# A change to a kernel

A Trainium2 kernel in raw Bass. Each change is traced through the code before it is run; then its result is given, and at the end why.

## The inputs

From the reference program:

~~~python
D_MODEL = 1024
BATCH = 1
SEQ = 1024
DEPTH = 1
MEM_LEN = 256
HEAD_DIM = 64
MIX_WIDTH = D_MODEL
DA_WIDTH = MIX_WIDTH // 2
SB_WIDTH = MIX_WIDTH - DA_WIDTH
DA_HEADS = DA_WIDTH // (2 * HEAD_DIM)
DA_V = 2 * HEAD_DIM
SB_HEADS = SB_WIDTH // HEAD_DIM
DA_Q_COLS = DA_HEADS * 2 * HEAD_DIM
DA_K_COLS = DA_HEADS * 2 * HEAD_DIM
DA_V_COLS = DA_HEADS * DA_V
SB_COLS = SB_HEADS * HEAD_DIM
IN_COLS = DA_Q_COLS + DA_K_COLS + DA_V_COLS + 3 * SB_COLS
ROT_DIM = HEAD_DIM // 4
ROPE_THETA = 500000.0
X_HEADS = 4
X_HEAD_DIM = D_MODEL // X_HEADS
D_FF = 4 * D_MODEL
Q_BLOCK = 128
EPS = 1e-6
MIX_WIDTH_2 = D_MODEL
ATTN_WIDTH = MIX_WIDTH_2 // 2
ATTN_Q_HEADS = ATTN_WIDTH // HEAD_DIM
ATTN_KV_HEADS = 2
KV_WIDTH = ATTN_KV_HEADS * HEAD_DIM
WINDOW = 128
ATTN_BLOCK = 128
RWKV_WIDTH = MIX_WIDTH_2 // 4
RWKV_HEADS = RWKV_WIDTH // HEAD_DIM
DECAY_LORA = 64
ICLR_LORA = 64
RWKV_LN_EPS = 64e-5
GLA_VAL_WIDTH = MIX_WIDTH_2 // 4
GLA_HEADS = 4
GLA_KEY_WIDTH = GLA_VAL_WIDTH // 2
def setup_inputs(seed=0):
    out = dict(first_inputs(seed))
    for name, value in second_inputs(seed + 1).items():
        if name != "x":
            out[name + "_2"] = value
    return out
def setup_inputs(seed=0):
    import zlib
    import numpy as np
    out = dict(_drawn_inputs(seed))
    spreads = {}
    factors = {'lambda_k1': 3.172,
     'lambda_q2': 3.367,
     'g_subln': 4.938,
     'g_cross': 8.0,
     'g_mem': 8.0,
     'g_mlp': 3.213,
     'norm_post_2': 4.094,
     'attn_sinks_2': 8.0,
     'rwkv_mu_w_2': 8.0,
     'rwkv_mu_a_2': 3.406,
     'rwkv_w2_2': 2.9,
     'rwkv_a0_2': 7.812,
     'rwkv_k_k_2': 11.116,
     'rwkv_k_a_2': 4.223,
     'rwkv_ln_w_2': 5.723,
     'rwkv_ln_b_2': 36.663,
     'gla_gk_b_2': 4.56,
     'gla_norm_w_2': 7.051}
    for name, (base, spread) in spreads.items():
        noise = np.random.default_rng([zlib.crc32(name.encode()), seed]).standard_normal(out[name].shape)
        drawn = base * np.exp(spread * noise) if base else spread * noise
        out[name] = __import__('jax').numpy.asarray(drawn.astype(out[name].dtype))
    for name, factor in factors.items():
        out[name] = (out[name] * factor).astype(out[name].dtype)
    return out
~~~

## The kernel

This version passes the check below. Parts that the changes do not touch are left out, as marked.

~~~python
import concourse.bass as bass
from concourse import mybir
from concourse.alu_op_type import AluOpType as ALU
from contextlib import ExitStack
import numpy as np
P = 128
D = 1024
T = 1024
KC = D // P
NT = T // P
HALF = 512
MEM = 256
# ... lines 13 to 15 left out
UNITS = 8
CREDIT = 2
PAD = 8
# ... lines 19 to 86 left out
def program(nc, xT_d, memT_d, pos_d, vec_d, const_d, bias_d, lora_d, w_d, out_d):
    F = mybir.dt.float32
    R = mybir.dt.float32r
# ... lines 90 to 93 left out
    with ctx:
# ... lines 95 to 102 left out
        def S(name):
            if name not in sems:
                sems[name] = ctx.enter_context(nc.semaphore(name))
            return sems[name]
        PS = ctx.enter_context(nc.psum_tensor("PS", [P, 8 * HALF], F))
        def bank(b, n=1):
            return PS[:, b * HALF:(b + n) * HALF]
        const = sb("const", [P, NCONST])
        vec = sb("vec", [P, NVEC])
        def cst(name):
            o, n = CONST[name]
            return const[:, o:o + n]
# ... lines 115 to 119 left out
        hT, uT, yT = h_all[:, :, PAD:PAD + T], u_all[:, :, :], y_all[:, :, :]
        NS = 4
        w_raw = sb("w_raw", [P, 2, D])
        w_hi, w_lo = sb("w_hi", [P, 2, D], R), sb("w_lo", [P, 2, D], R)
# ... lines 124 to 128 left out
        arena, arena_r = arena_t[:, :], arena_rt[:, :]
        def U(k, lo=0, hi=T):
            return uT[:, k, PAD + lo:PAD + hi]
        def pair(high, low):
            return lambda k, lo, hi: (high(k, lo, hi), low(k, lo, hi))
        def in_u(k, lo, hi):
            return u_r[:, k, PAD + lo:PAD + hi]
        def in_h(k, lo, hi):
            return h_r[:, k, PAD + lo:PAD + hi]
        def in_y(k, lo, hi):
            return y_r[:, k, lo:hi]
# ... lines 140 to 143 left out
        def high(e, out, x):
            return e.activation(out, x, ACT.Copy)
        def low(e, out, x, hi_part):
            return e.tensor_tensor(out, x, hi_part.bitcast(F), ALU.subtract)
# ... lines 148 to 150 left out
            def take(self, n):
                self.at += n
                assert self.at <= 17472, self.at
                return arena[:, self.at - n:self.at]
        def W(g, k):
            return w_hi[:, g % 2, k * P:(k + 1) * P], w_lo[:, g % 2, k * P:(k + 1) * P]
        w_in = [S("w_in0"), S("w_in1")]
        UNIT_MAIN = 3 * UNITS
# ... lines 159 to 168 stand in the diff
            if what == "next q":
                pool.wait_ge(S("proj_mm"), PROJ * u + 8)
                split_panel(pool, 3 * u + 3, 0, 3 * u + 3, 0)
            else:
# ... lines 173 to 181 stand in the diff
        NB = 6 * HALF
        NATURAL = [(k, h) for k in range(KC) for h in range(2)]
        FIRST_BY_HALF = [(0, 0), (1, 0), (0, 1), (1, 1)] + NATURAL[4:]
        LAST_BY_HALF = NATURAL[:-4] + [(6, 0), (7, 0), (6, 1), (7, 1)]
        NORM_SQUARES = {"mix": [(k, h) for h in range(2) for k in range(KC)], "mem": [(k, 0) for k in range(KC)], "x": NATURAL,
                        "mlp": LAST_BY_HALF, "fin": [(k + KC * x, h) for k, h in LAST_BY_HALF for x in range(2)], "post": LAST_BY_HALF}
        NORM_ADDS = {n: [] if n == "mix" else [(k, h) for k, h in NORM_SQUARES[n] if k % KC] for n in NORM_SQUARES}
        for _h in range(2):
            NORM_ADDS["fin"].insert(NORM_ADDS["fin"].index((2 * KC - 1, _h)) + 1, ("both", _h))
# ... lines 191 to 193 left out
        def norm_at(table, n, item):
            names = list(table)
            return sum(len(table[x]) for x in names[:names.index(n)]) + table[n].index(item) + 1
        def norm_cols(n, h):
            return slice(h * HALF, (h + 1) * HALF) if n != "mem" else slice(0, MEM)
        def norm_square(act, n, k, h, src, scale=1.0):
            act.activation(norm_sq[n](k)[:, norm_cols(n, h)], src, ACT.Square, scale=scale).then_inc(S("norm_sq_ready"), 1)
# ... lines 201 to 213 left out
        def norm_pe(pe, n, h):
            if n == "fin1":
                pe.wait_ge(S("norm_added"), norm_at(NORM_ADDS, "fin", ("both", h)))
                src, at = norm_sq["fin"](0), NB
            elif n == "fin":
                pe.wait_ge(S("norm_added"), norm_at(NORM_ADDS, n, ("both", h)))
                src, at = norm_sq["fin"](KC), 4 * HALF
            else:
                pe.wait_ge(S("norm_added"), norm_at(NORM_ADDS, n, (KC - 1, h)))
                src, at = norm_sq[n](0), NB
            c = norm_cols(n, h)
            pe.matmul(PS[:, at + c.start:at + c.stop], cst("ones"), src[:, c], start=True, stop=True).then_inc(S("norm_summed"), 1)
# ... lines 226 to 231 left out
        def norm_root(act, n, h, rs):
# ... lines 233 to 239 left out
            act.activation(rs[:, c], rs[:, c], ACT.Exp, scale=-0.5).then_inc(S("norm_rstd"), 1)
        def norm_ready(n, h):
            return S("norm_rstd"), norm_at(NORM_ROOTS, n, h)
# ... lines 243 to 245 left out
        def split_from(n):
            names = list(SPLIT_PIECES)
            return sum(SPLIT_PIECES[x] for x in names[:names.index(n)])
        def split_ready(n, pieces=None):
            return S("split_low"), split_from(n) + (SPLIT_PIECES[n] if pieces is None else pieces)
        def wait_split(pe, n, h):
            return lambda k: pe.wait_ge(*split_ready(n, KC * h + k + 1))
        def split_cols(n, h):
            return (0, MEM) if n == "mem" else (h * HALF, (h + 1) * HALF)
        def split_act(act, n, h, src, hi_place, ready, ks=range(KC), shift=None):
            lo, hi = split_cols(n, h)
            for k in ks:
                for sem, v in ready(k):
                    act.wait_ge(sem, v)
                if shift is None:
                    high(act, hi_place(k, lo, hi), src(k, lo, hi)).then_inc(S("split_high"), 1)
                else:
                    act.activation(hi_place(k, lo, hi), src(k, lo, hi), ACT.Identity, bias=shift(k)).then_inc(S("split_high"), 1)
        def split_dve(dve, n, h, src, hi_place, lo_place, norm=None, shift=None, ks=range(KC + 1)):
            lo, hi = split_cols(n, h)
            for k in ks:
                if norm is not None and k < KC:
                    source, gain, rs, name = norm
                    if k == 0:
                        dve.wait_ge(*norm_ready(name, h))
                    dve.scalar_tensor_tensor(src(k, lo, hi), source(k, lo, hi), gain(k), rs[:, lo:hi], ALU.mult, ALU.mult)\
                       .then_inc(S("norm_out"), 1)
                if k >= 1:
                    dve.wait_ge(S("split_high"), split_from(n) + KC * h + k)
                    hi_part = hi_place(k - 1, lo, hi)
                    if shift is None:
                        low(dve, lo_place(k - 1, lo, hi), src(k - 1, lo, hi), hi_part).then_inc(S("split_low"), 1)
                    else:
                        dve.scalar_tensor_tensor(lo_place(k - 1, lo, hi), src(k - 1, lo, hi), shift(k - 1), hi_part.bitcast(F),
                                                 ALU.add, ALU.subtract).then_inc(S("split_low"), 1)
        def in_(t):
            return lambda k, lo, hi: t[:, k, lo:hi]
        def chunk_product(pe, g, b, x, h, width=T, ready=None, order=range(KC), free=None):
            w = min(width, HALF)
            for k in order:
                if ready is not None:
                    ready(k)
                f, m = product(pe, b[:, :w], W(g, k), x(k, h * HALF, h * HALF + w), k == order[0], k == order[-1])
                if k == order[0] and (h == 0 if free is None else free):
                    f.then_inc(S("weight_free"), 1)
            return m
        def panel_product(pe, n, g, banks, evac_from, x, width, ready, order):
            for h in range(max(1, width // HALF)):
                pe.wait_ge(S(n + "_evac"), evac_from + h)
                chunk_product(pe, g, banks[h], x, h, width, ready=ready(h) if ready else None, order=order)\
                    .then_inc(S("gemm_mm"), 1)
        GEMM_FROM = {"wo": 0, "xk": 16, "xv": 24, "xq": 32, "xo": 48, "out2": 64}
        def frees(pieces, q):
# ... lines 299 to 310 stand in the diff
            p, h = pieces[q]
            piece_done(dve, n, q)
            dst = hT[:, p, h * HALF:(h + 1) * HALF]
            dve.tensor_tensor(dst, dst, bank(q % 4), ALU.add).then_inc(S(n + "_evac"), 1)
        def gemm_banks(j, halves):
            return [bank((halves * j + h) % 4) for h in range(halves)]
        def gemm_pe(pe, n, g0, count, x, ready, width=T, order=range(KC)):
            halves = max(1, width // HALF)
            with loop(pe, count // NS) as i:
                for j in range(NS):
                    panel_in(pe, NS * i + (g0 + j))
                    panel_product(pe, n, g0 + j, gemm_banks(j, halves), halves * (NS * i + j) + 1, x, width,
                                  ready if j == 0 else None, order)
        def gemm_evac(e, n, count, width, one, done=0):
            halves = max(1, width // HALF)
            with loop(e, count // NS) as i:
                for j in range(NS):
                    for h in range(halves):
                        e.wait_ge(S("gemm_mm"), halves * (NS * i + j + done) + (GEMM_FROM[n] + h + 1))
                        one(i, j, h, gemm_banks(j, halves)[h][:, :min(width, HALF)])
        ar = Arena()
        raw = ar.take(6 * HALF).rearrange("p (c t) -> p c t", c=6)
# ... lines 333 to 355 left out
        def proj_pe(pe, u, c):
# ... lines 357 to 360 left out
            if what == "ada":
                pe.wait_ge(w_in[1], 48 * u + 16 * (h + 1))
                for k in range(KC):
                    m = pe.matmul(b[:, 0:1], w_raw[:, 1, k * P:(k + 1) * P], cact[:, k:k + 1], start=(k == 0), stop=(k == KC - 1))
            else:
                if h == 0:
                    panel_in(pe, 3 * u + UNIT_PANEL[what])
                m = chunk_product(pe, UNIT_PANEL[what], b, u_mix, h, ready=wait_split(pe, "mix", h) if first else None,
                                  free=(h == 1) if first and what == "k" else None)
            m.then_inc(S("proj_mm"), 1)
        def proj_act(act, u, c):
            act.wait_ge(S("proj_mm"), PROJ * u + c + 1)
            what, h = (FIRST_CHUNKS if isinstance(u, int) else CHUNKS)[c]
            if what == "ada":
                act.activation(ada[:, bass.ds(3 * u + h, 1)] if not isinstance(u, int) else ada[:, 3 * u + h:3 * u + h + 1],
                               bank(c % 2)[:, 0:1], ACT.Copy).then_inc(S("proj_evac"), 1)
# ... lines 377 to 381 left out
        def turn_tiles(pe, b, src, n=4):
# ... lines 383 to 451 left out
        def da_act(act, i):
            act.preload_act_table_set("natural_log_exp_and_others")
            act.wait_ge(S("v_turned"), i + 1)
            act.activation(Vh[:, :, :].rearrange("p t f -> p (t f)"), bank(6, 2), ACT.Copy).then_inc(S("v_ready"), 1)
# ... lines 456 to 463 left out
            def copy_turned(t, rd):
                n = min(4, t + 1 - 4 * rd) * P
                act.wait_ge(S("tr_ready"), 12 * i + rounds(t) + rd + 1)
                act.activation(wgtT[:, 4 * P * rd:4 * P * rd + n], bank(6)[:, :n], ACT.Copy).then_inc(S("tr_copied"), 1)
            def take_o(h):
                act.wait_ge(S("av_ready"), 8 * i + 4 * h + 4)
                act.activation(oT[:, h * HALF:(h + 1) * HALF], bank(7), ACT.Copy).then_inc(S("o_evac"), 1)
# ... lines 471 to 490 left out
            act.activation(osq, bank(6, 2), ACT.Ln, bias=cst("eps"), scale=1.0 / P).then_inc(S("olog_ready"), 1)
            act.wait_ge(S("olog_ready"), i + 2)
            act.activation(osq, osq, ACT.Exp, scale=-0.5).then_inc(S("orstd_ready"), 1)
        def da_dve(dve, i):
            for x, dst in enumerate((qh, kh)):
                src = raw[:, 2 * x:2 * x + 2, :].rearrange("p c t -> p (c t)")
                dve.wait_ge(S("rot_ready"), 2 * i + x + 1)
                dve.tensor_tensor(dst, src, cosT, ALU.mult).then_inc(S("rope_part"), 1)
# ... lines 499 to 549 left out
        def sb_pe(pe, j, last):
# ... lines 551 to 555 left out
            for s in range(SB_N + 2):
# ... lines 557 to 567 left out
                if 1 <= s <= SB_N:
# ... lines 569 to 578 left out
                    if n in SB_CARRY:
                        if n > SB_CARRY[0]:
                            pe.wait_ge(S("sb_decay"), len(SB_CARRY) * j + SB_CARRY.index(n))
# ... lines 582 to 599 left out
        def sb_act(act, j, last):
            act.preload_act_table_set("natural_log_exp_and_others")
            act.wait_ge(S("proj_evac"), PROJ * (j + 4) + 9)
            for dst, c in ((qh, 0), (kh, 2)):
                act.activation(dst, raw[:, c:c + 2, :].rearrange("p c t -> p (c t)"), ACT.Copy).then_inc(S("sb_qkv"), 1)
            act.wait_ge(S("v_turned"), j + 5)
            act.activation(Vh[:, :, :].rearrange("p t f -> p (t f)"), bank(6, 2), ACT.Copy).then_inc(S("sb_qkv"), 1)
# ... lines 607 to 609 left out
            for s in range(SB_N + 1):
                if s < SB_N:
# ... lines 612 to 616 left out
                    act.activation(sb_cols(ab, s), sb_cols(ab, s), ACT.Exp, scale=-1.0).then_inc(S("sb_exp"), 1)
                    act.wait_ge(S("sb_exp"), SB_N * j + s + 1)
                    act.activation(sb_cols(ab, s), sb_cols(ab, s), ACT.Ln, bias=1.0).then_inc(S("sb_ln"), 1)
                if s >= 1:
# ... lines 621 to 626 left out
                    if n in SB_CARRY:
# ... lines 628 to 631 left out
                        act.activation(Eb[:, n % 2, :hi - lo], bank(7)[:, :hi - lo], ACT.Exp, scale=-1.0).then_inc(S("sb_decay"), 1)
# ... lines 633 to 635 left out
            act.activation(yT[:, bass.ds(j + 4, 1), :].rearrange("p o t -> p (o t)") if not isinstance(j, int) else yT[:, j + 4, :],
                           acc, ACT.Copy).then_inc(S("sb_y_ready"), 1)
        def sb_dve(dve, j):
            for s in range(SB_N + 2):
                if s < SB_N:
                    kb, lo, hi, diag = sb_item(s)
                    dve.wait_ge(S("sb_ln"), SB_N * j + s + 1)
                    if s >= 2:
                        n = s - 2
                        dve.wait_ge(S("sb_e"), SB_N * j + n + 1)
                        if n in SB_CARRY:
                            dve.wait_ge(S("sb_total"), len(SB_CARRY) * j + SB_CARRY.index(n) + 1)
                    soft = dve.scalar_tensor_tensor(sb_cols(sp, s), sb_z(s), 0.0, sb_cols(ab, s), ALU.max, ALU.add)
                    if diag:
                        soft.then_inc(S("sb_soft"), 1)
                        dve.wait_ge(S("sb_soft"), len(SB_DIAG) * j + SB_DIAG.index(s) + 1)
                        d = sp[:, s % 2, :, :P]
                        dve.tensor_tensor(d, d, cst("sb_strict").unsqueeze(1).broadcast_to([P, 2, P]), ALU.mult).then_inc(S("sb_sp"), 1)
# ... lines 654 to 668 left out
        def sb_pool(pool, j, last):
            pool.wait_ge(S("sb_qkv"), 3 * j + 1)
            pool.sem_inc(S("sb_acc_zero"), 1)
# ... lines 672 to 676 left out
        mraw = ar.take(KC * MEM).rearrange("p (k t) -> p k t", k=KC)
        mT = ar.take(KC * MEM).rearrange("p (k t) -> p k t", k=KC)
        mem_split_high, mem_split_low = (in_(arena_r[:, x * KC * MEM:(x + 1) * KC * MEM].rearrange("p (k t) -> p k t", k=KC))
                                         for x in range(2))
        mem_split = pair(mem_split_high, mem_split_low)
        m_rs, x_rs = ar.take(MEM), pos_f
        KcT = ar.take(KC * MEM).rearrange("p (k t) -> p k t", k=KC)
        Vc = ar.take(2 * D).rearrange("p (t f) -> p t f", t=2)
        VcT = arena[:, ar.at:ar.at + KC * MEM].rearrange("p (k t) -> p k t", k=KC)
        qcT = ar.take(KC * T).rearrange("p (k t) -> p k t", k=KC)
# ... lines 687 to 715 stand in the diff
                        for q in range(2):
                            m = pe.transpose(bank(2 + t % 2)[:, (2 * kt + q) * P:(2 * kt + q + 1) * P],
                                             Px[:, t % 2, q, kt * P:(kt + 1) * P], cst("ident"))
                    m.then_inc(S("x_turned"), 1)
# ... lines 720 to 743 stand in the diff
                        act.activation(Px[:, s % 2, q, :], bank(s % 2)[:, q * MEM:(q + 1) * MEM], ACT.Exp,
                                       bias=nm[:, 2 * s + q:2 * s + q + 1], accum_out=el[:, 2 * s + q:2 * s + q + 1])\
# ... lines 746 to 752 stand in the diff
                    dve.wait_ge(S("x_scores"), 4 * i + s + 1)
                    dve.reduce_max(nm[:, 2 * s:2 * s + 2], bank(s % 2).rearrange("p (q t) -> p q t", q=2), AX,
                                   negate=True).then_inc(S("x_nmax"), 1)
                if 1 <= s <= 4:
                    t = s - 1
                    dve.wait_ge(S("x_exp"), 8 * i + 2 * t + 2)
                    dve.reciprocal(er[:, 2 * t:2 * t + 2], el[:, 2 * t:2 * t + 2]).then_inc(S("x_recip"), 1)
                    dve.wait_ge(S("x_recip"), 4 * i + t + 1)
# ... lines 761 to 772 stand in the diff
        rl = [t[:, x * HALF:(x + 1) * HALF] for t in (ar.take(T), pos_f) for x in range(2)]
        ul_r = arena_r[:, 0:KC * T].rearrange("p (k t) -> p k t", k=KC)
        hid_r = arena_r[:, KC * T:2 * KC * T].rearrange("p (k t) -> p k t", k=KC)
        f_rs = arena[:, 2 * KC * T:2 * KC * T + T]
        norm_sq["mlp"] = norm_sq["post"] = lambda k: hid[:, k, :]
        norm_sq["fin"] = lambda k: ul[:, KC - 1 - k, :] if k < KC else U(k - KC)
        u_mlp = pair(in_u, lambda k, lo, hi: ul_r[:, k, lo:hi])
        x_hid = pair(in_y, lambda k, lo, hi: hid_r[:, k, lo:hi])
        DOWN_LAST = LAST_BY_HALF
        def down_pieces(g):
            return DOWN_LAST if isinstance(g, int) and g == 3 else NATURAL
        def mlp_pe(pe, g, after={}):
            pieces = FIRST_BY_HALF + [(KC + p, h) for p, h in down_pieces(g)]
            for q in range(32):
                p, h = pieces[q]
                if min(x for x in range(32) if pieces[x][0] == p) == q:
# ... lines 789 to 793 left out
                ready = None
                if isinstance(g, int) and g == 0 and p < 2:
                    ready = wait_split(pe, "mlp", h)
                if q in (16, 17):
                    ready = lambda k, h=h: pe.wait_ge(S("hid_split"), 16 * g + FIRST_BY_HALF.index((k, h)) + 1)
                chunk_product(pe, p, bank(q % 4), u_mlp if q < 16 else x_hid, h, ready=ready, free=frees(pieces, q)).then_inc(S("mlp_mm"), 1)
                for n, part in after.get(q, ()):
                    norm_pe(pe, n, part)
        def mlp_act(act, g):
            for q in range(17):
# ... lines 804 to 808 left out
                if q >= 1:
# ... lines 810 to 812 left out
                    high(act, y_r[:, c, cols], hid[:, c, cols]).then_inc(S("hid_high"), 1)
        def mlp_dve(dve, g):
            for q in range(17):
# ... lines 816 to 819 left out
                if q >= 1:
# ... lines 821 to 823 left out
                    low(dve, hid_r[:, c, cols], hid[:, c, cols], y_r[:, c, cols]).then_inc(S("hid_split"), 1)
# ... lines 825 to 834 left out
        def p2_pe(pe, q):
# ... lines 836 to 841 left out
            m = chunk_product(pe, G2 + p, bank(P2_BANK[q]), u_two, h, ready=wait_split(pe, "u2", h) if p < 2 else None,
                              free=frees(P2_PIECES, q))
# ... lines 844 to 859 left out
        def p2_act(act, q):
# ... lines 861 to 863 left out
            func, scale = ACT.Copy, 1.0
            if p < 4:
                dst, scale = aq[:, p, cols], 0.125
# ... lines 867 to 870 left out
            elif p == 6:
                dst, scale = gq[:, cols], 32 ** -0.5
# ... lines 873 to 886 left out
            act.activation(dst, b, func, scale=scale).then_inc(S("p2_evac"), 1)
# ... lines 888 to 899 left out
        def swa_pe(pe):
# ... lines 901 to 905 left out
            for s in range(18):
                if s < 16:
# ... lines 908 to 910 left out
                    for c in range(2):
                        for par in range(2):
                            r = slice(64 * par, 64 * par + 64)
                            src = ak if par == g else akx
# ... lines 915 to 930 left out
                if 1 <= s <= 16:
# ... lines 932 to 935 left out
                    else:
                        pe.wait_ge(S("v_copied"), 5)
# ... lines 938 to 942 left out
        def swa_act(act):
            act.wait_ge(S("v_turned"), V_WINDOW)
            act.activation(av.rearrange("p t f -> p (t f)"), bank(4, 2), ACT.Copy).then_inc(S("v_copied"), 1)
            for s in range(17):
# ... lines 947 to 957 left out
                if s >= 1:
# ... lines 959 to 961 left out
                    act.activation(pTw[:, lo // P:2, :, :].rearrange("p k h q -> p (k h q)"), bank(4 + lo // P, 2 - lo // P),
                                   ACT.Copy).then_inc(S("sw_tcopied"), 1)
# ... lines 964 to 1011 left out
        def gla_pe(pe, between):
# ... lines 1013 to 1029 left out
            for l in range(LEVELS):
# ... lines 1031 to 1045 left out
                if l == 0:
                    pe.wait_ge(S("v_copied"), 9)
# ... lines 1048 to 1076 left out
        def gla_act(act, between):
            act.dma_start(g_lora, lora_d[:, T:T + 256]).then_inc(S("glora_in"), 16)
            act.wait_ge(S("v_turned"), V_LINEAR)
            for x in range(2):
                for h in range(2):
                    act.activation(gv[:, 4 * h:4 * h + 4, x * P:(x + 1) * P], bank(4 + 2 * x + h).rearrange("p (t f) -> p t f", t=4),
                                   ACT.Copy).then_inc(S("v_copied"), 1)
            act.wait_ge(S("glora_in"), 16)
            high(act, gl_hi, g_lora).then_inc(S("small_high"), 1)
            act.wait_ge(S("gl_down"), 1)
            act.activation(gt, PS[0:16, 0:T], ACT.Copy).then_inc(S("gl_down_taken"), 1)
# ... lines 1088 to 1093 left out
            act.activation(gtmp, gtmp, ACT.Exp, scale=-1.0).then_inc(S("gl_soft"), 1)
            act.wait_ge(S("gl_soft"), 3)
            act.activation(gtmp, gtmp, ACT.Ln, bias=1.0).then_inc(S("gl_soft"), 1)
            for l in range(1, LEVELS + 1):
                if l < LEVELS:
                    act.wait_ge(S("gl_diff"), l)
                    act.activation(lv[:, l % 2, :], lv[:, l % 2, :], ACT.Exp, scale=1.0 / 16).then_inc(S("gl_exp"), 1)
# ... lines 1101 to 1103 left out
            act.activation(g_k, g_k, ACT.Exp, scale=1.0 / 16).then_inc(S("gl_end_exp"), 1)
            act.activation(g_q, gb, ACT.Exp, scale=1.0 / 16).then_inc(S("gl_end_exp"), 1)
            act.activation(elast.unsqueeze(2), last_of, ACT.Exp, scale=1.0 / 16).then_inc(S("gl_end_exp"), 1)
            act.wait_ge(S("gl_kt"), 1)
            act.activation(gkt, bank(4, 2).rearrange("p (c f) -> p c f", c=CH), ACT.Copy).then_inc(S("gl_kt_taken"), 1)
# ... lines 1109 to 1113 left out
            for hp in range(2):
# ... lines 1115 to 1117 left out
                act.activation(gsq[:, hp, :], bank(4, 2), ACT.Ln, bias=cst("eps5"), scale=1.0 / 64).then_inc(S("gl_log"), 1)
                act.wait_ge(S("gl_log"), hp + 1)
                act.activation(gsq[:, hp, :], gsq[:, hp, :], ACT.Exp, scale=-0.5).then_inc(S("gl_rstd"), 1)
        def gla_dve(dve, between):
            dve.memset(rkv[:, :, 0:PAD], 0.0).then_inc(S("rkv_pad"), 1)
            dve.wait_ge(S("small_high"), SMALL_GK)
            low(dve, gl_lo, g_lora, gl_hi).then_inc(S("small_low"), 1)
# ... lines 1125 to 1151 left out
            for l in range(LEVELS):
                if 1 <= l < LEVELS - 1:
                    diff(l + 1)
                for half in range(2):
# ... lines 1156 to 1158 left out
                    for h in range(4):
                        dst = gA[:, h, 4 * half:4 * half + 4, :]
                        src = bank(h).rearrange("p (c t) -> p c t", c=4)
                        if l == 0:
                            dve.tensor_tensor(dst, src, cst("ident").unsqueeze(1).broadcast_to([P, 4, P]), ALU.mult)\
                               .then_inc(S("gl_taken"), 1)
                        else:
                            o = CONST["level"][0] + (l - 1) * P
                            mask = const[:, o:o + P].bitcast(I32).unsqueeze(1).broadcast_to([P, 4, P])
                            dve.copy_predicated(dst, mask, src).then_inc(S("gl_taken"), 1)
# ... lines 1169 to 1229 left out
        class Pair:
# ... lines 1231 to 1244 left out
            def bank(self, b, n=1):
                return bank(4 * self.p + b, n)
            def two(self, b, part):
# ... lines 1248 to 1286 left out
        def rw_pre_act(act):
            for h in range(2):
                act.wait_ge(S("lora_mm"), h + 1)
                act.activation(lt[0:64, h * HALF:(h + 1) * HALF], bank(h)[0:64, :], ACT.Tanh).then_inc(S("lora_out"), 1)
                act.activation(lt[64:128, h * HALF:(h + 1) * HALF], bank(h)[64:128, :], ACT.Copy).then_inc(S("lora_out"), 1)
        def rw_pre_dve(dve):
# ... lines 1293 to 1298 left out
            for x in range(6):
                if x >= 2:
                    dve.wait_ge(S("rkv_mixed"), x - 1)
                dve.tensor_tensor(mixd[x % 2], rkv[:, x, PAD - 1:PAD + T - 1], rkv[:, x, PAD:], ALU.subtract).then_inc(S("rkv_diff"), 1)
# ... lines 1303 to 1648 left out
        def y3_act(act, n):
# ... lines 1650 to 1652 left out
            high(act, in_h(k, lo, hi), yT[:, k, lo:hi]).then_inc(S("split_high"), 1)
        def y3_dve(dve, n):
            k, lo, hi = Y3[n]
            dve.wait_ge(S("split_high"), split_from("y3") + n + 1)
            low(dve, in_y(k, lo, hi), yT[:, k, lo:hi], in_h(k, lo, hi)).then_inc(S("split_low"), 1)
        def y3_ready(pe, h):
            return lambda k: pe.wait_ge(*split_ready("y3", max(n for n in range(len(Y3)) if Y3[n][0] == k and Y3[n][1] <= h * HALF) + 1))
# ... lines 1660 to 1666 left out
        def _(sync):
# ... lines 1668 to 1670 left out
            def load_panel(g, x):
                sync.dma_start(w_raw[:, x, :], w_d[bass.ds(g, 1), :, :].rearrange("o p n -> p (o n)")).then_inc(w_in[x], 16)
            with loop(sync, UNITS) as u:
                for s in range(3):
                    sync.wait_ge(S("w_split"), 3 * u + (s + CREDIT))
# ... lines 1676 to 1678 left out
            sync.wait_ge(S("w_split"), UNIT_MAIN + CREDIT)
# ... lines 1680 to 1682 left out
            with loop(sync, LATER // 2 - 1) as i:
                for x in range(2):
                    sync.wait_ge(S("w_split"), 2 * i + (UNIT_MAIN + CREDIT + x + 1))
# ... lines 1686 to 1692 left out
        def _(dve):
# ... lines 1694 to 1710 left out
            dve.tensor_scalar(ang, posf, cst("inv_freq"), None, ALU.mult).then_inc(S("ang_step"), 1)
# ... lines 1712 to 1734 left out
            dve.sem_inc(S("wo_evac"), 4)
            for h in range(2):
                split_dve(dve, "y1", h, in_(yT), in_u, in_y)
# ... lines 1738 to 1741 left out
            def add_wo(q):
                piece_add(dve, "wo", NATURAL, q)
                if q >= 3:
                    norm_add(dve, "x", *NATURAL[q - 1])
            for q in range(8):
                add_wo(q)
            split_dve(dve, "mem", 0, in_(mT), mem_split_high, mem_split_low, (in_(mraw), lambda k: vcol("g_mem", k), m_rs, "mem"))
            for q in range(8, 16):
                add_wo(q)
            dve.wait_ge(S("wo_evac"), 20)
            dve.sem_inc(S("xk_evac"), 4)
# ... lines 1753 to 1764 stand in the diff
                    dve.wait_ge(S("xo_evac"), q + 5)
                    dve.sem_inc(S("dn_evac"), 1)
            def sum_mlp(q):
                if LAST_BY_HALF[q][0] > 0:
                    norm_add(dve, "mlp", *LAST_BY_HALF[q])
            mlp_norm = (in_(hT), lambda k: vcol("g_mlp", k), f_rs, "mlp")
# ... lines 1771 to 1776 left out
            split_dve(dve, "mlp", 0, in_(ul), in_u, in_(ul_r), mlp_norm, ks=range(3))
            sum_mlp(14)
            add_xo(15)
            split_dve(dve, "mlp", 0, in_(ul), in_u, in_(ul_r), mlp_norm, ks=range(3, 4))
# ... lines 1781 to 1848 left out
            def final(h, ks):
                c = slice(h * HALF, (h + 1) * HALF)
                for k in ks:
                    if k == 0:
                        dve.wait_ge(*norm_ready("post", h))
# ... lines 1854 to 1868 left out
        def _(pool):
            pool.sem_inc(S("w_split"), CREDIT)
            pool.wait_ge(S("const_in"), 16)
            split_panel(pool, 0, 0, 0, 0)
            with loop(pool, 5) as u:
                for what in ("k", "v", "next q"):
                    split_unit_panel(pool, u, what)
            with loop(pool, 3) as j:
# ... lines 1877 to 1885 stand in the diff
            split_later_panel(pool, (LATER - 8) // 2, 1)
            with loop(pool, 3) as i:
                for x in range(2):
                    split_later_panel(pool, i + (LATER - 8) // 2 + 1, x)
        @block.scalar
        def _(act):
# ... lines 1892 to 1915 left out
            act.sem_inc(S("proj_evac"), 1)
            act.sem_inc(S("olog_ready"), 1)
# ... lines 1918 to 1925 left out
            act.activation(cosT, posf, ACT.Sin, bias=cst("half_pi"), scale=-1.0).then_inc(S("ang_ready"), 1)
# ... lines 1927 to 1937 left out
            for h in range(2):
                split_act(act, "y1", h, in_(yT), in_u, lambda k: [(S("da_y_ready"), k + 1) if k < 4 else (S("sb_y_ready"), k - 3)])
# ... lines 1940 to 1942 left out
            def x_square(q):
                k, h = NATURAL[q]
                act.wait_ge(S("wo_evac"), q + 5)
                norm_square(act, "x", k, h, hT[:, k, h * HALF:(h + 1) * HALF])
            for q in range(8):
                x_square(q)
            norm_root(act, "mem", 0, m_rs)
# ... lines 1950 to 1983 stand in the diff
                norm_square(act, "mlp", k, h, hT[:, k, h * HALF:(h + 1) * HALF])
            def mlp_split(h, ks):
                split_act(act, "mlp", h, in_(ul), in_u, lambda k: [norm_out("mlp", k, h)], ks)
            for q in range(15):
                mlp_square(q)
# ... lines 1989 to 1995 left out
            with loop(act, 2) as g:
                mlp_act(act, g + 1)
            mlp_act(act, 3)
            def fin_square(q):
                k, h = LAST_BY_HALF[q]
                src = hT[:, k, h * HALF:(h + 1) * HALF]
# ... lines 2002 to 2007 left out
                else:
                    c = slice(h * HALF, (h + 1) * HALF)
                    act.dma_start(park_d[:, k, c], src).then_inc(S("parked" if h == 0 else "park_late"), 16)
# ... lines 2011 to 2025 left out
            for q in range(12):
                p2_act(act, q)
                if q == 3:
                    for h in range(2):
                        norm_root(act, "fin1", h, pos_f)
                    act.wait_ge(*norm_ready("fin1", 1))
# ... lines 2032 to 2051 left out
            act.dma_start(uT[:, :, PAD:], park_d[:, 0:KC, :]).then_inc(S("parked"), 16)
            act.dma_start(pos_f, park_d[:, KC, :]).then_inc(S("parked"), 16)
            act.sem_inc(S("out2_evac"), 4)
            for q in range(16):
# ... lines 2056 to 2058 left out
                act.activation(Z[:, k, h * HALF:(h + 1) * HALF], bank(q % 4), ACT.Copy).then_inc(S("out2_evac"), 1)
# ... lines 2060 to 2063 left out
        def _(pe):
            pe.sem_inc(S("weight_free"), CREDIT)
            pe.wait_ge(S("const_in"), 16)
            pe.wait_ge(S("lam_prod"), 2)
            pe.matmul(bank(0)[:, 0:2], cst("ones"), lamt[:, 0:2], start=True, stop=True).then_inc(S("lam_sum"), 1)
# ... lines 2069 to 2073 left out
            with loop(pe, 4) as i:
                da_pe(pe, i)
            with loop(pe, 3) as j:
                sb_pe(pe, j, False)
            sb_pe(pe, 3, True)
            for q in range(16):
                piece_pe(pe, "wo", UNIT_MAIN, NATURAL, q, pair(in_u, in_y), ready=wait_split(pe, "y1", q) if q < 2 else None)
                if q == 7:
                    norm_pe(pe, "mem", 0)
            gemm_pe(pe, "xk", UNIT_MAIN + 8, 8, mem_split, lambda h: wait_split(pe, "mem", h), width=MEM)
# ... lines 2084 to 2101 stand in the diff
            with loop(pe, 2) as g:
                mlp_pe(pe, g + 1)
            mlp_pe(pe, 3, {30: [("fin", 0)]})
            for q in range(12):
                p2_pe(pe, q)
                if q == 0:
# ... lines 2108 to 2132 left out
def lay_out(inputs):
# ... lines 2134 to 2148 left out
    order = [4 * x + 2 * c + par for x in range(2) for par in range(2) for c in range(2)]
# ... lines 2150 to 2198 left out
~~~

## The check

Each version is built for the chip and then run in the instruction-level simulator with its race detector on. The run must end, and the outputs must be finite and agree with the reference within bounds. A version can fail by a data race, a semaphore race, a deadlock, NaN or inf, wrong values, a read of memory that it has not written, or a refusal by the build. The simulator fills memory that was never written with NaN and refuses most reads of bytes that still belong to an earlier tile.

## Change 1, to the kernel above

~~~diff
--- before.py
+++ after.py
@@ -159,10 +159,13 @@
         LATER = w_d.shape[0] - 2 * UNIT_MAIN
         def panel_in(pe, m):
             pe.wait_ge(S("w_split"), m + (1 + CREDIT))
-        def split_panel(pool, m, raw, came, place):
-            pool.wait_ge(w_in[raw], 16 * came + 16)
-            pool.tensor_tensor(w_hi[:, place, :], w_raw[:, raw, :], cst("ones")[:, 0:1].broadcast_to([P, D]), ALU.mult)\
-                .then_inc(S("w_high"), 1)
+        def panel_high(e, raw, came, place):
+            e.wait_ge(w_in[raw], 16 * came + 16)
+            return w_hi[:, place, :], w_raw[:, raw, :]
+        def split_panel(pool, m, raw, came, place, taken=False):
+            if not taken:
+                out, src = panel_high(pool, raw, came, place)
+                pool.tensor_tensor(out, src, cst("ones")[:, 0:1].broadcast_to([P, D]), ALU.mult).then_inc(S("w_high"), 1)
             pool.wait_ge(S("w_high"), m + 1)
             low(pool, w_lo[:, place, :], w_raw[:, raw, :], w_hi[:, place, :]).then_inc(S("w_split"), 1)
         def split_unit_panel(pool, u, what):
@@ -173,9 +176,13 @@
                 s = 1 if what == "k" else 2
                 pool.wait_ge(S("weight_free"), 3 * u + (s + CREDIT))
                 split_panel(pool, 3 * u + s, 0, 3 * u + s, s % 2)
-        def split_later_panel(pool, two, x):
+        def split_later_panel(pool, two, x, taken=False):
             pool.wait_ge(S("weight_free"), 2 * two + (UNIT_MAIN + x + CREDIT))
-            split_panel(pool, 2 * two + (UNIT_MAIN + x), x, two + UNIT_MAIN, x)
+            split_panel(pool, 2 * two + (UNIT_MAIN + x), x, two + UNIT_MAIN, x, taken)
+        def take_panel(act, n):
+            act.wait_ge(S("weight_free"), UNIT_MAIN + n + CREDIT)
+            out, src = panel_high(act, n % 2, n // 2 + UNIT_MAIN, n % 2)
+            high(act, out, src).then_inc(S("w_high"), 1)
         SMALL_GK, SMALL_WA = 1, 3
         def loop(e, n):
             return e.Fori(0, n)
@@ -299,12 +306,13 @@
             p = pieces[q][0]
             before = max([x for x in range(len(pieces)) if pieces[x][0] == p - 1], default=-1)
             return q == min(x for x in range(before + 1, len(pieces)) if pieces[x][0] == p)
-        def piece_pe(pe, n, g0, pieces, q, x, ready=None, order=range(KC)):
+        def piece_pe(pe, n, g0, pieces, q, x, ready=None, order=range(KC), banks=(0, 1, 2, 3)):
             p, h = pieces[q]
             if min(y for y in range(16) if pieces[y][0] == p) == q:
                 panel_in(pe, g0 + p)
             pe.wait_ge(S(n + "_evac"), q + 1)
-            chunk_product(pe, g0 + p, bank(q % 4), x, h, ready=ready, order=order, free=frees(pieces, q)).then_inc(S("gemm_mm"), 1)
+            chunk_product(pe, g0 + p, bank(banks[q % len(banks)]), x, h, ready=ready, order=order, free=frees(pieces, q))\
+                .then_inc(S("gemm_mm"), 1)
         def piece_done(e, n, q):
             e.wait_ge(S("gemm_mm"), GEMM_FROM[n] + q + 1)
         def piece_add(dve, n, pieces, q):
@@ -687,29 +695,57 @@
         norm_sq["x"] = lambda k: qcT[:, k, :]
         norm_sq["mem"] = lambda k: KcT[:, k, :]
         ar2 = Arena()
-        kx = ar2.take(2 * MEM).rearrange("p (c t) -> p c t", c=2)
-        vx = ar2.take(2 * MEM).rearrange("p (t f) -> p t f", t=2)
         Px = ar2.take(4 * MEM).rearrange("p (b q t) -> p b q t", b=2, q=2)
         pT = ar2.take(2 * T).rearrange("p (t q) -> p t q", t=2)
         assert ar2.at <= 2 * KC * MEM
-        qx = uT[:, 0:2, PAD:PAD + T]
         def dyn(t, k, n, lo=0, hi=None):
             return t[:, bass.ds(k, n), lo:hi]
+        XQ_BANKS = (6, 7)
+        XQ_AT = UNIT_MAIN + 24
+        def xq_pe(pe, q):
+            piece_pe(pe, "xq", XQ_AT, NATURAL, q, pair(in_u, in_y), ready=wait_split(pe, "x", q) if q < 2 else None, banks=XQ_BANKS)
+        def xq_act(act, q):
+            p, h = NATURAL[q]
+            piece_done(act, "xq", q)
+            act.activation(qcT[:, p, h * HALF:(h + 1) * HALF], bank(XQ_BANKS[q % 2]), ACT.Copy, scale=1.0 / 16).then_inc(S("xq_evac"), 1)
+        def x_fill(i, s):
+            return 4 * i + 4 + s if i < 3 and s < 4 else None
+        Y2 = [(k, h) for h in range(2) for k in range(6)] + [(6, 0), (7, 0), (6, 1), (7, 1)]
+        def y2_fill(i, s):
+            return range(3 * s, 3 * s + 3) if i == 3 and s < 4 else ()
+        def y2_act(act, n):
+            k, h = Y2[n]
+            if n == 0:
+                piece_done(act, "xq", 15)
+            act.wait_ge(S("x_o_evac"), 4 * (k // 2) + 2 * h + k % 2 + 1)
+            high(act, in_u(k, h * HALF, (h + 1) * HALF), qcT[:, k, h * HALF:(h + 1) * HALF]).then_inc(S("split_high"), 1)
+        def y2_dve(dve, n):
+            k, h = Y2[n]
+            dve.wait_ge(S("split_high"), split_from("y2") + n + 1)
+            low(dve, in_y(k, h * HALF, (h + 1) * HALF), qcT[:, k, h * HALF:(h + 1) * HALF], in_u(k, h * HALF, (h + 1) * HALF))\
+                .then_inc(S("split_low"), 1)
+        def y2_ready(pe, h):
+            return lambda k: pe.wait_ge(*split_ready("y2", max(Y2.index((j, h)) for j in range(k + 1)) + 1))
         def x_pe(pe, i):
-            pe.wait_ge(S("x_copied"), 3 * i + 3)
+            pe.wait_ge(S("xq_evac"), 4 * i + 4 + len(XQ_BANKS))
+            if i == 0:
+                pe.wait_ge(S("xv_evac"), 12)
+                pe.wait_ge(S("v_copied"), 4)
             for s in range(6):
                 if s < 4:
-                    if s >= 2:
+                    if 4 * i + s >= 2:
                         pe.wait_ge(S("x_exp"), 8 * i + 2 * s - 2)
                     for q in range(2):
                         lo = (2 * s + q) * P
                         for c in range(2):
-                            m = pe.matmul(bank(s % 2)[:, q * MEM:(q + 1) * MEM], qx[:, c, lo:lo + P], kx[:, c, :],
+                            m = pe.matmul(bank(s % 2)[:, q * MEM:(q + 1) * MEM], qcT[:, 2 * i + c, lo:lo + P], KcT[:, 2 * i + c, :],
                                           start=(c == 0), stop=(c == 1))
                     m.then_inc(S("x_scores"), 1)
+                if x_fill(i, s) is not None:
+                    xq_pe(pe, x_fill(i, s))
                 if 1 <= s <= 4:
                     t = s - 1
-                    if t >= 2:
+                    if 4 * i + t >= 2:
                         pe.wait_ge(S("x_tcopied"), 4 * i + t - 1)
                     pe.wait_ge(S("x_probs"), 8 * i + 2 * t + 2)
                     for kt in range(2):
@@ -720,24 +756,23 @@
                 if s in (3, 5):
                     h = s // 4
                     pe.wait_ge(S("x_tcopied"), 4 * i + 2 * h + 2)
-                    if h == 1:
-                        pe.wait_ge(S("x_o_evac"), 4 * i + 2)
+                    if 2 * i + h >= 1:
+                        pe.wait_ge(S("x_o_evac"), 4 * i + 2 * h)
                     for dc in range(2):
                         for kt in range(2):
-                            m = pe.matmul(bank(4 + dc), vx[:, kt, dc * P:(dc + 1) * P], pT[:, kt, h * HALF:(h + 1) * HALF],
-                                          start=(kt == 0), stop=(kt == 1))
+                            c = i * MEM + dc * P
+                            m = pe.matmul(bank(4 + dc), Vc[:, kt, c:c + P], pT[:, kt, h * HALF:(h + 1) * HALF], start=(kt == 0), stop=(kt == 1))
                         m.then_inc(S("x_o_mm"), 1)
         def x_act(act, i):
-            act.activation(qx, dyn(qcT, 2 * i, 2), ACT.Copy).then_inc(S("x_copied"), 1)
-            act.activation(kx, dyn(KcT, 2 * i, 2), ACT.Copy).then_inc(S("x_copied"), 1)
-            act.activation(vx, Vc[:, :, bass.ds(i * MEM, MEM)], ACT.Copy).then_inc(S("x_copied"), 1)
             def turned(t):
                 act.wait_ge(S("x_turned"), 4 * i + t + 1)
+                if i >= 1:
+                    act.wait_ge(S("x_o_mm"), 4 * i - 2 + t // 2 * 2)
                 act.activation(pT[:, :, t * MEM:(t + 1) * MEM], bank(2 + t % 2).rearrange("p (k q) -> p k q", k=2),
                                ACT.Copy).then_inc(S("x_tcopied"), 1)
             for s in range(5):
                 if s < 4:
-                    if s >= 2:
+                    if 4 * i + s >= 2:
                         act.wait_ge(S("x_turned"), 4 * i + s - 1)
                     act.wait_ge(S("x_nmax"), 4 * i + s + 1)
                     for q in range(2):
@@ -746,7 +781,10 @@
                            .then_inc(S("x_exp"), 1)
                 if s >= 1:
                     turned(s - 1)
-            act.wait_ge(S("x_o_mm"), 4 * i + 4)
+                if x_fill(i, s) is not None:
+                    xq_act(act, x_fill(i, s))
+                for n in y2_fill(i, s):
+                    y2_act(act, n)
         def x_dve(dve, i):
             for s in range(6):
                 if s < 4:
@@ -761,12 +799,13 @@
                     for q in range(2):
                         dve.tensor_scalar(Px[:, t % 2, q, :], Px[:, t % 2, q, :], er[:, 2 * t + q:2 * t + q + 1], None,
                                           ALU.mult).then_inc(S("x_probs"), 1)
+                for n in y2_fill(i, s):
+                    y2_dve(dve, n)
                 if s in (3, 5):
                     h = s // 4
                     for dc in range(2):
                         dve.wait_ge(S("x_o_mm"), 4 * i + 2 * h + dc + 1)
-                        dve.tensor_copy(yT[:, bass.ds(2 * i + dc, 1), h * HALF:(h + 1) * HALF].rearrange("p o t -> p (o t)"),
-                                        bank(4 + dc)).then_inc(S("x_o_evac"), 1)
+                        dve.tensor_copy(qcT[:, 2 * i + dc, h * HALF:(h + 1) * HALF], bank(4 + dc)).then_inc(S("x_o_evac"), 1)
         ar = Arena()
         ul = ar.take(KC * T).rearrange("p (k t) -> p k t", k=KC)
         hid = ar.take(KC * T).rearrange("p (k t) -> p k t", k=KC)
@@ -1753,12 +1792,12 @@
             norm_add(dve, "x", *NATURAL[15])
             for h in range(2):
                 split_dve(dve, "x", h, in_(yT), in_u, in_y, (in_(hT), lambda k: vcol("g_cross", k), x_rs, "x"))
-            with loop(dve, 4) as i:
+            for i in range(4):
                 x_dve(dve, i)
             dve.wait_ge(S("x_o_evac"), 16)
             dve.sem_inc(S("xo_evac"), 4)
-            for h in range(2):
-                split_dve(dve, "y2", h, in_(yT), in_u, in_y)
+            for n in range(12, 16):
+                y2_dve(dve, n)
             def add_xo(q):
                 piece_add(dve, "xo", LAST_BY_HALF, q)
                 if q >= 12:
@@ -1877,9 +1916,15 @@
                 sb_pool(pool, j, False)
             sb_pool(pool, 3, True)
             split_later_panel(pool, 0, 1)
-            with loop(pool, (LATER - 8) // 2 - 1) as i:
+            with loop(pool, 3) as i:
                 for x in range(2):
                     split_later_panel(pool, i + 1, x)
+            with loop(pool, 8) as i:
+                for x in range(2):
+                    split_later_panel(pool, i + 4, x, True)
+            with loop(pool, (LATER - 8) // 2 - 12) as i:
+                for x in range(2):
+                    split_later_panel(pool, i + 12, x)
             split_later_panel(pool, (LATER - 8) // 2, 0)
             for hf in range(2):
                 rw_pool(pool, hf)
@@ -1950,34 +1995,39 @@
             split_act(act, "mem", 0, in_(mT), mem_split_high, lambda k: [norm_out("mem", k, 0)])
             for q in range(8, 16):
                 x_square(q)
+                if q in (13, 15):
+                    take_panel(act, 8 + (q - 13) // 2)
             def x_split(h, ks):
                 split_act(act, "x", h, in_(yT), in_u, lambda k: [norm_out("x", k, h)], ks)
-            def take_k(i, j, h, b):
-                act.activation(dyn(KcT, NS * i + j, 1).rearrange("p o t -> p (o t)"), b, ACT.Copy).then_inc(S("xk_evac"), 1)
-            def take_v(i, j, h, b):
-                act.activation(dyn(VcT, NS * i + j, 1).rearrange("p o t -> p (o t)"), b, ACT.Copy).then_inc(S("xv_evac"), 1)
-            def take_q(i, j, h, b):
-                act.activation(dyn(qcT, NS * i + j, 1, h * HALF, (h + 1) * HALF).rearrange("p o t -> p (o t)"), b,
-                               ACT.Copy, scale=1.0 / 16).then_inc(S("xq_evac"), 1)
-            gemm_evac(act, "xk", 8, MEM, take_k)
+            for j in range(8):
+                act.wait_ge(S("gemm_mm"), GEMM_FROM["xk"] + j + 1)
+                act.activation(KcT[:, j, :], bank(j % 4)[:, :MEM], ACT.Copy).then_inc(S("xk_evac"), 1)
+                if j < 7:
+                    take_panel(act, 10 + j)
             act.wait_ge(S("xk_evac"), 12)
             act.sem_inc(S("xv_evac"), 4)
             for h in range(2):
                 norm_root(act, "x", h, x_rs)
+                if h == 0:
+                    take_panel(act, 17)
+            act.wait_ge(*norm_ready("x", 1))
+            act.sem_inc(S("xq_evac"), len(XQ_BANKS))
             for j in range(8):
+                act.wait_ge(S("gemm_mm"), GEMM_FROM["xv"] + j + 1)
+                act.activation(VcT[:, j, :], bank(j % 4)[:, :MEM], ACT.Copy).then_inc(S("xv_evac"), 1)
+                if j < 6:
+                    take_panel(act, 18 + j)
                 x_split(j // 4, range(2 * (j % 4), 2 * (j % 4) + 2))
-                act.wait_ge(S("gemm_mm"), GEMM_FROM["xv"] + j + 1)
-                take_v(j // NS, j % NS, 0, gemm_banks(j, 1)[0][:, :MEM])
+            xq_act(act, 0)
             act.wait_ge(S("v_turned"), V_MEM)
             for b in range(4):
-                act.activation(Vc[:, b // 2, b % 2 * HALF:(b % 2 + 1) * HALF], bank(4 + b), ACT.Copy).then_inc(S("v_copied"), 1)
-            act.sem_inc(S("xq_evac"), 4)
-            gemm_evac(act, "xq", 8, T, take_q)
-            act.wait_ge(S("xq_evac"), 20)
-            with loop(act, 4) as i:
+                act.activation(Vc[:, b // 2, b % 2 * HALF:(b % 2 + 1) * HALF], bank(2 + b), ACT.Copy).then_inc(S("v_copied"), 1)
+            for q in range(1, 4):
+                xq_act(act, q)
+            for i in range(4):
                 x_act(act, i)
-            for h in range(2):
-                split_act(act, "y2", h, in_(yT), in_u, lambda k: [(S("x_o_evac"), 4 * (k // 2) + 3 + k % 2)])
+            for n in range(12, 16):
+                y2_act(act, n)
             def mlp_square(q):
                 k, h = LAST_BY_HALF[q]
                 act.wait_ge(S("xo_evac"), q + 5)
@@ -2084,18 +2134,20 @@
             for h in range(2):
                 norm_pe(pe, "x", h)
             gemm_pe(pe, "xv", UNIT_MAIN + 16, 8, mem_split, lambda h: wait_split(pe, "mem", h), width=MEM)
+            for q in range(2):
+                xq_pe(pe, q)
             pe.wait_ge(S("xv_evac"), 12)
-            pe.wait_ge(*norm_ready("x", 1))
             for t in range(2):
                 for b in range(2):
                     for x in range(4):
-                        m = pe.transpose(bank(4 + 2 * t + b)[:, x * P:(x + 1) * P], VcT[:, 4 * b + x, t * P:(t + 1) * P], cst("ident"))
+                        m = pe.transpose(bank(2 + 2 * t + b)[:, x * P:(x + 1) * P], VcT[:, 4 * b + x, t * P:(t + 1) * P], cst("ident"))
             m.then_inc(S("v_turned"), 1)
-            gemm_pe(pe, "xq", UNIT_MAIN + 24, 8, pair(in_u, in_y), lambda h: wait_split(pe, "x", h))
-            with loop(pe, 4) as i:
+            for q in range(2, 4):
+                xq_pe(pe, q)
+            for i in range(4):
                 x_pe(pe, i)
             for q in range(16):
-                piece_pe(pe, "xo", UNIT_MAIN + 32, LAST_BY_HALF, q, pair(in_u, in_y), ready=wait_split(pe, "y2", q) if q < 2 else None)
+                piece_pe(pe, "xo", UNIT_MAIN + 32, LAST_BY_HALF, q, pair(in_u, in_y), ready=y2_ready(pe, q) if q < 2 else None)
                 if q == 14:
                     norm_pe(pe, "mlp", 0)
             mlp_pe(pe, 0, {0: [("mlp", 1)]})
~~~

### Trace

1. Hunks in order.
- `panel_high`, `split_panel(..., taken)`, `take_panel`: the high half of a weight panel may be written by ScalarE. Touches `w_raw`, `w_hi`, `w_in`, `weight_free`, `w_high`.
- `piece_pe(..., banks=)`: PSUM bank choice.
- X section: `kx`, `vx`, `qx` go. `XQ_BANKS = (6, 7)`, `xq_pe`, `xq_act`, the y2 helpers and a static `x_pe`/`x_act`/`x_dve` come; the attention output goes to `qcT`.
- DVE body: static loop, y2 tail of four pieces.
- Pool body: two = 1..3, then 4..11 taken, then from 12.
- ACT body: `take_panel` calls, static xk/xv evacuation, `xq_act(0)` before the `v_turned` wait, `Vc` read from banks 2 to 5.
- PE body: `xq_pe` 0, 1 before the V transposes; transposes into banks 2 to 5; `xq_pe` 2, 3 after; `y2_ready`.

2. Are all panels split once? ACT takes 8 and 9 (q = 13, 15), 10..16 (j < 7), 17 (h == 0) and 18..23 (j < 6). Pool's taken loop gives 2*4 = 8 up to 2*11+1 = 23. The next loop starts at two = 12 and runs `(LATER - 8) // 2 - 12` trips, ending at the old last value. The sets match.

3. Can `w_high`, now incremented by two engines, be met by the wrong increment? `take_panel(8)` waits `weight_free` >= 24+8+2 = 34, so the first matmul of panel 7 of "wo" has completed. That matmul stood behind `panel_in`, hence behind Pool's `w_split` and its `w_high` increment 32. ACT's increment makes 33, and Pool waits for m+1 = 33. When Pool resumes at panel 24 it waits for panel 23 to start, which follows ACT's last increment. The same chain orders the `w_hi` write after the readers of panel n-2. Operands are SBUF fp32 to float32r through `high`, a form used elsewhere. No race there.

4. Does ACT stall on its own panels? `take_panel(9)` needs panel 8 started: that panel is high-split by ACT at q = 13, the mem split was issued before the q loop, and DVE raises `xk_evac` after add 15, whose `norm_add` needs square 14, already issued by ACT. At xk j = 0, panel 10 needs panel 9 started, with `xk_evac` >= 2 against a credit of 4. At j = 6, panel 16 needs panel 15, taken one trip earlier. Panel 17 needs panel 16 started, which follows both `norm_pe` calls on PE; those need squares already issued. In xv, j = 5 needs panel 22, taken at j = 4. No cycle.

5. Banks 6 and 7: `norm_pe(x)` writes from `NB = 6 * HALF`, and ACT reads them in `norm_root`. `xq_evac` gets 2 only after `norm_ready("x", 1)`. `xq_pe(0)` waits 1, `xq_pe(1)` waits 2, `xq_pe(2)` waits 3. The banks are ordered. The transposes at banks 2 to 5 follow `xv_evac` >= 12 = 4 + 8, so the xv banks 0 to 3 are empty.

6. Now the SBUF target of `xq_act(0)`. It writes `qcT[:, 0, 0:512]`. Where is `qcT`? The kept lines read `VcT = arena[:, ar.at:ar.at + KC * MEM]` and then `qcT = ar.take(KC * T)`. `take` returns `arena[:, self.at - n:self.at]` after advancing, so `qcT` begins exactly at the old `ar.at`, where `VcT` begins. The takes before it are 2048 + 2048 + 256 + 2048 + 2048 = 8448 if the arena starts fresh (its reset is in left-out lines); with 8192 for `qcT` that is 16640 of 17472. `VcT` (2048 columns) therefore covers `qcT[:, 0:2, :]`, and `qcT[:, 0, 0:512]` is `VcT[:, 0:2, :]`.

7. Who reads `VcT` last? PE: `pe.transpose(bank(2 + 2 * t + b)..., VcT[:, 4 * b + x, ...])`, completion marked by `v_turned`. Is the write held until then? ACT's sequence is the j = 7 evacuation, `x_split(1, 6..7)`, `xq_act(act, 0)`, and only afterwards `act.wait_ge(S("v_turned"), V_MEM)`. The only wait inside `xq_act(0)` is `piece_done`, `gemm_mm` >= 32 + 0 + 1 = 33. PE raises that at the end of `xq_pe(0)`, then runs `xq_pe(1)`, waits `xv_evac` >= 12, and transposes.

8. Could something indirect order them? For write after read, ACT would need a signal from the transposes; `gemm_mm` 33 is raised before they are issued. For the transposes to come after the write, PE would need `xq_evac` 3, but `xq_pe(1)` waits for 2, met by the credit alone. `xv_evac` 12 comes from the j = 7 evacuation, before `xq_act(0)`. Neither direction has an edge. In likely timing, ACT writes 512 columns while PE runs the products of piece 1, so the transposes for b = 0, x = 0 and 1 would read scaled q in place of V. The old code had all q evacuation behind the `v_turned` wait. Later pieces 1 to 3 do stand behind `v_turned`; only piece 0 escapes.

9. Remaining places. `x_pe(i)` waits `xq_evac` 4i+6, which is pieces 0..4i+3 and so chunks 2i and 2i+1: covered. DVE's output into `qcT[:, 2i+dc, half h]` follows `x_o_mm` at s = 3 or 5; the scores reading half 0 (s = 0, 1) are earlier on PE. `pT` reuse waits `x_o_mm` 4i-2+2*(t//2), at i = 1, t = 0 value 2, the h = 0 products of head 0: right. y2: n = 0 waits for xq piece 15 before writing `in_u`; n = 0..11 uses k <= 5, whose outputs need `x_o_evac` at most 12. The `y2_ready` h = 1, k = 6 index is 14, in range.

10. Weighing: panel sharing, banks, counts and the attention reuse hold. The write of q piece 0 over `VcT[:, 0:2]` while PE's transposes read it is unordered on every schedule, so the race detector should report it. Wrong V values would follow from the same fault but come later, at the output comparison. The forecast is a data race between ScalarE's write of `qcT` and TensorE's read of `VcT`.

Verdict before the run: it fails with a data race (chance of passing: 4 in 100).

### Result

The version failed with a data race.

~~~text
RaceCondition: Single-core race (core 0)
READ(arena) without proper synchronization with prior op WRITE(arena) which is Activation instruction #611, but this READ is only synchronized with Activation instructions through #610.
Prior Instruction I-3899 : ACT Activation wait:S[gemm_mm]>=33 out=[dt.float32@arena_set+8448:[[17472, 128], [1, 512]]] in=[dt.float32@PS_set+3072:[[4096, 128], [1, 512]], 0, 0.0625, 0] func=ActivationFunctionType.Copy  update:S[xq_evac]++1
Current Instruction I-7308 :  PE Matmult wait:S[xv_evac]>=12 out=[dt.float32@PS_set+1024:[[4096, 128], [1, 128]]] in=[dt.float32@const_set:[[2951, 128], [1, 128]], dt.float32@arena_set+8448:[[17472, 128], [1, 128]]] start_tensor_calc=True stop_tensor_calc=True is_transpose=True tile_size=(128, 128) tile_position=(0, 0) 
~~~

## Trying a fix

Steps 6 to 8 found it: I-3899 is `xq_act(act, 0)`, writing 512 columns at arena 8448 after `gemm_mm` >= 33; I-7308 is the first `VcT` transpose. The repair must put that write behind `v_turned`, where pieces 1 to 3 already stand, leaving both early products in place.

~~~diff
--- before.py
+++ after.py
@@ -2019,6 +2019,6 @@
                     take_panel(act, 18 + j)
                 x_split(j // 4, range(2 * (j % 4), 2 * (j % 4) + 2))
+            act.wait_ge(S("v_turned"), V_MEM)
             xq_act(act, 0)
-            act.wait_ge(S("v_turned"), V_MEM)
             for b in range(4):
                 act.activation(Vc[:, b // 2, b % 2 * HALF:(b % 2 + 1) * HALF], bank(2 + b), ACT.Copy).then_inc(S("v_copied"), 1)
~~~

The last transpose raises `v_turned`, so the write of piece 0 now follows every read of `VcT`. No cycle appears: `xq_pe(0)` and `xq_pe(1)` run on the credit of 2, the transposes need only `xv_evac` 12, and `xq_pe(2)` alone needs piece 0 evacuated. Counts and space stay the same. The remaining risk is a second race hidden later, in the static attention or the shared panels, though the printed waits there hold up. Chance of passing: 86 in 100.

The patched version passed the check.

The run confirms that the reordered wait removes the reported race and hides no later failure in the simulator; the patched version was not run on a chip. It cures the fault. It gives up the early evacuation of piece 0, which could overlap the products of piece 1 and the transposes; both early products stay. The forecast's "`xq_pe(2)` alone needs piece 0 evacuated" is false: `xq_pe(3)` waits `xq_evac` 4 and `x_pe(0)` waits 6, which also need it. The printed lines show no other place to mend.

## Why change 1 failed

The rule is that a view laid at `ar.at` without `take` shares its columns with the tile that the next `take` returns, so once the view has been filled, a write to the shared columns of that tile must be ordered after the view's last read of them. It comes from the two definitions of `VcT` and `qcT`. Before the change, ACT waited for `v_turned` and copied `Vc` before it raised the `xq_evac` credit, so every q evacuation stood behind the transposes.

A chip could be harmed too: the Trainium skill's architecture page calls unsynced concurrent access to the same memory a real hazard, and an early write would put scaled q in place of V (not run).

The trace in hindsight. The forecast of the trace was right, and its deciding steps 6, 7 and 8 hold. Step 6 assumed a fresh arena, as that reset is left out; the printed message settles it. Step 8 called it likely that the write lands before the reads; the report names the write as the prior instruction and the read as the current one, which agrees with that order in the simulator and says nothing of the order on a chip. The doubts closed in steps 2 to 5 and 9 (panel sharing, banks 6 and 7, `pT` reuse, y2 counts) concern lines that stand unchanged in the patched version, whose pass supports them in the simulator without testing any alone. The wrong V values in step 10 are a consequence of the same race, not a second fault, and go with the repair.

To carry over. When a change moves a write ahead of a wait, or issues products early, compute the arena columns of the destination and look for any other view of the same columns, such as one made without `take`; then check that the moved write is still ordered after the last read of the old data there.
